# A change to a kernel

A Trainium2 kernel in raw Bass. Each change is traced through the code before it is run; then its result is given, and at the end why.

## The inputs

From the reference program:

~~~python
D_MODEL = 1024
BATCH = 1
SEQ = 512
DEPTH = 1
N_META = 16
SSM_WIDTH = D_MODEL // 2
SSM_GROUP = 16
SSM_GROUPS = SSM_WIDTH // SSM_GROUP
SSM_STATE = 64
MLSTM_WIDTH = D_MODEL // 2
MLSTM_HEADS = 4
MLSTM_HEAD_DIM = MLSTM_WIDTH // MLSTM_HEADS
MLSTM_CHUNK = 64
QK_CONV = 4
FFN_DIM = 2816
FFN_CONV = 3
NORM_EPS = 1e-6
PAD_LOG_INPUT_GATE = -1e4
IN_WIDTHS = (SSM_WIDTH, MLSTM_WIDTH, MLSTM_WIDTH, MLSTM_WIDTH, MLSTM_WIDTH, MLSTM_HEADS, MLSTM_HEADS, D_MODEL, D_MODEL)
IN_SPLITS = tuple(int(s) for s in np.cumsum(IN_WIDTHS)[:-1])
N_IN = int(sum(IN_WIDTHS))
HEAD_DIM = 64
N_HEADS = D_MODEL // HEAD_DIM
N_MOBA = N_HEADS // 4
N_FOX = (N_HEADS - N_MOBA) // 2
N_DIL = N_HEADS - N_MOBA - N_FOX
N_ALIBI = N_MOBA + N_DIL
MOBA_BLOCK = 256
MOBA_TOPK = 3
MOBA_QCHUNK = 32
FOX_QBLOCK = 128
DIL_PAIRS = ((128, 1), (512, 4), (2048, 16))
DIL_BLOCK = 128
D_FF = 4 * D_MODEL
QKV_COLS = 3 * D_MODEL
FOX_GATE_COLS = N_FOX * HEAD_DIM
W_MOBA = N_MOBA * HEAD_DIM
EPS = 1e-6
def setup_inputs(seed=0):
    out = dict(first_inputs(seed))
    for name, value in second_inputs(seed + 1).items():
        if name != "x":
            out[name + "_2"] = value
    return out
def setup_inputs(seed=0):
    import zlib
    import numpy as np
    out = dict(_drawn_inputs(seed))
    spreads = {}
    factors = {'g_mix_post': 3.292,
     'ssm_lambda_re': 8.0,
     'b_qk_conv': 4.444,
     'g_head_norm': 3.896,
     'g_ffn_pre': 3.214,
     'g_ffn_post': 4.757,
     'b_ffn_conv': 4.746,
     'attn_norm_2': 5.109,
     'b_forget_2': 3.489,
     'q_gain_2': 8.0,
     'k_gain_2': 8.0,
     'out_gain_2': 6.346,
     'mlp_norm_2': 4.356}
    for name, (base, spread) in spreads.items():
        noise = np.random.default_rng([zlib.crc32(name.encode()), seed]).standard_normal(out[name].shape)
        drawn = base * np.exp(spread * noise) if base else spread * noise
        out[name] = __import__('jax').numpy.asarray(drawn.astype(out[name].dtype))
    for name, factor in factors.items():
        out[name] = (out[name] * factor).astype(out[name].dtype)
    return out
~~~

## The kernel

This version passes the check below. Parts that the changes do not touch are left out, as marked.

~~~python
import math
from contextlib import contextmanager
import concourse.bass as bass
import numpy as np
from concourse import mybir
P = 128
D_MODEL = 1024
KT = D_MODEL // P
# ... lines 9 to 14 stand in the diff
STEP = 4
CHUNKS = T1 // STEP
SEG = CHUNKS // 2
# ... lines 18 to 20 left out
N_MOBA, N_FOX = 4, 6
# ... lines 22 to 27 left out
FOX_TILES = (2, 3, 4)
# ... lines 29 to 37 left out
U_U, U_GATES, U_Q, U_K, U_V, U_O, U_GA = 0, 4, 5, 9, 13, 17, 21
U_GLU = U_GA + 16
U_MERGE = U_GLU + 2
U_OUT = U_MERGE + KT
# ... lines 42 to 69 left out
        self.eng, self.steps, self.n, self.shift, self.last = eng, steps, {}, {}, None
# ... lines 71 to 75 left out
    def do(self, ins, sem=None):
        sem = sem or self.steps
        ins.then_inc(sem, 1)
        self.n[sem.name] = self.n.get(sem.name, 0) + 1
        self.last = (sem, self.value(sem))
# ... lines 81 to 85 left out
        before = dict(self.n)
# ... lines 87 to 91 left out
        for sem, k in per_trip.items():
# ... lines 93 to 100 left out
def build(nc, w_units, x_t, cols_in, consts_in, sel_in, ssm_b_in, ssm_c_in, alibi_in, dil_in, out):
# ... lines 102 to 104 left out
    def fixed(name, shape, dt=fp32):
# ... lines 106 to 109 left out
        at = place[0]
        place[0] += size
        return at
    def at(name, shape, where, dt=fp32):
# ... lines 114 to 119 left out
    hhi = fixed("h_hi", [KT, T1], f32r)
    hlo = fixed("h_lo", [KT, T1], f32r)
    Z2 = region(tile528)
    sq = [fixed(f"sq{j}", [T1]) for j in range(2)]
    acc = fixed("acc", [T1])
    rs = fixed("rs", [T1])
# ... lines 126 to 129 left out
    small = fixed("small", [500])
# ... lines 131 to 133 left out
    R = region(16 * T1 * 4 + 3 * 4 * T1 * 4)
# ... lines 135 to 144 left out
    ybhi = at("yb_hi", [HEADS1, T1], Z2, f32r)
    yblo = at("yb_lo", [HEADS1, T1], Z2 + 4 * T1 * 4, f32r)
    ysum = at("y_sum", [KT, T1], Z2)
    u = at("u", [CT, 4, CHUNKS], Zu)
    ya = at("y_a", [CT, T1], Zu)
    Wm = at("w_mlstm", [1360], Zu)
    num = at("num", [T1], Zu + 5440)
# ... lines 152 to 164 left out
    G = at("gates", [2 * KT, T1], R)
    og = at("o_gate", [HEADS1, T1], R + 16 * T1 * 4)
    yahi = at("ya_hi", [CT, T1], R + 20 * T1 * 4, f32r)
    yalo = at("ya_lo", [CT, T1], R + 24 * T1 * 4, f32r)
    fahi = at("ffn_hi", [KT, SEQ], R, f32r)
    falo = at("ffn_lo", [KT, SEQ], R + 16384, f32r)
    gp = [at(f"gate_pad{j}", [T1 + 2], R + 32768 + 2144 * j) for j in range(2)]
    cg = [at(f"gate_conv{j}", [SEQ], R + 37056 + 2048 * j) for j in range(2)]
    tup = [at(f"up{j}", [SEQ], R + 41152 + 2048 * j) for j in range(2)]
# ... lines 174 to 191 left out
    identr = at("ident_r", [P], Zv, f32r)
    maskr = at("mask_qk_r", [P], Zv + 512, f32r)
    dilr = at("dil_mask_r", [2, SEQ], Zv + 1024, f32r)
# ... lines 195 to 200 left out
    PS = nc.alloc_psum_tensor("ps", [P, 8, 512], fp32)
    sems = {}
    def sem(name):
        if name not in sems:
            sems[name] = nc.alloc_semaphore(name)
        return sems[name]
    raw_in = [sem(f"raw_in{j}") for j in range(RING)]
    hi_ready, lo_ready = sem("hi_ready"), sem("lo_ready")
    unit_done, evacuated = sem("unit_done"), sem("evacuated")
# ... lines 210 to 212 left out
    def sm(name):
        j = PAIRS * SLOTS.index("ni" if name == "ai" else name)
        return small[:, j:j + PAIRS]
    r2c = small[:, 0:20]
    esel = small[:, 300:300 + KT]
    nm, rsum, rinv = (small[:, 32 + 8 * j:40 + 8 * j] for j in range(3))
    gms, gy, gtmp = (small[:, 64 + 16 * j:76 + 16 * j] for j in range(3))
    def col(name, j=0, n=1, p0=0, p1=P):
# ... lines 221 to 226 stand in the diff
        return t.bitcast(fp32)
    def c_at(j):
# ... lines 229 to 231 left out
    QB = [(0, 0), (2, 0), (0, 128), (1, 0)]
    T_ORDER = (1, 3, 0, 2)
    block = nc.Block()
    with block as block:
# ... lines 236 to 263 left out
        def _(act):
# ... lines 265 to 274 left out
            def squares(norm, src, first_wait):
                for m in range(KT):
                    first_wait(m)
                    if m == 0:
                        act.wait_ge(sem("rs_ready"), norm)
                        A.do(dn.activation(acc[:, 0:src(0).shape[-1]], src(0), ACT.Square), sem("sq_ready"))
                    else:
                        if m >= 3:
                            act.wait_ge(sem("sq_added"), 6 * POST.index(norm) + m - 2)
                        A.do(dn.activation(sq[m % 2][:, 0:src(m).shape[-1]], src(m), ACT.Square), sem("sq_ready"))
            def tile_square(norm, m, src):
                if m == 0 and norm:
                    act.wait_ge(sem("rs_ready"), norm)
                if m >= 2:
                    act.wait_ge(sem("tile_summed"), (KT - 1) * PRE.index(norm) + m - 1)
                A.do(dn.activation(sq[m % 2][:, 0:src.shape[-1]], src, ACT.Square), sem("tile_sq"))
            def rsqrt(norm, n):
                act.wait_ge(sem("ms_ready"), norm + 1)
                A.do(dn.activation(acc[:, 0:n], rs[:, 0:n], ACT.Abs_reciprocal_sqrt), sem("rsqrt_ready"))
# ... lines 294 to 341 left out
            def conv_taps(m):
# ... lines 343 to 350 left out
                for k in range(1, 4):
                    if k == 3:
                        act.wait_ge(sem("tap_added"), 3 * m + 1)
                    A.do(dn.activation(sq[k % 2][:, 0:T1 - k], src[:, 0:T1 - k], ACT.Identity,
                                       scale=col("w_qk", 8 * (3 - k) + m)), sem("tap_ready"))
# ... lines 356 to 377 left out
            def mlstm_num(h):
                act.wait_ge(sem("nd_mm"), h + 1)
                if h:
                    act.wait_ge(sem("yb_lo"), h)
                A.do(dn.activation(two(acc[:, :]), PS[:, 6:8, 0:HALF], ACT.Square), sem("densq_ready"))
                A.do(dn.activation(two(num[:, :]), PS[:, 4:6, 0:HALF], ACT.Copy))
                A.do(dn.activation(two(sq[0][:, :]), PS[:, 4:6, 0:HALF], ACT.Square), sem("numsq_ready"))
            def mlstm_out(h):
# ... lines 386 to 392 stand in the diff
                    rsqrt(0, T1)
# ... lines 394 to 428 left out
                if n == K_AFTER:
                    act.wait_ge(sem("k_mm"), 1)
                    A.do(dn.activation(kst[:, :, :], PS[:, 4, :].rearrange("p (a b) -> p a b", a=CT), ACT.Copy), sem("k_out"))
                    act.wait_ge(sem("kz"), 1)
                    A.fence()
                    for s in range(STEP):
                        for g in range(4):
                            k = 32 * (STEP - s)
                            A.do(dn.activation(kblk[32 * s:32 * s + 32, :, g, 32 * s:P], kst[32 * g:32 * g + 32, :, 0:k],
                                               ACT.Copy), sem("k_ready") if g == 3 else None)
# ... lines 439 to 444 left out
                if n in VT_AFTER:
# ... lines 446 to 448 left out
                    A.do(dn.activation(vs[:, 0:4, P * j:P * j + P], PS[:, 6, :].rearrange("p (a b) -> p a b", a=4), ACT.Copy))
                    A.do(dn.activation(vs[0:16, 4, P * j:P * j + P], PS[0:16, 7, 0:P], ACT.Copy), sem("vs_ready"))
# ... lines 451 to 457 stand in the diff
                        A.do(dn.activation(yahi[:, j, :], ya[:, j, :], ACT.Copy), sem("ya_hi"))
                if n >= U_GA - 1:
# ... lines 460 to 466 stand in the diff
                split_hi(n + LOOK)
# ... lines 468 to 498 stand in the diff
                A.do(dn.activation(dst, tup[f % 2][:, :], ACT.Copy), sem("fa_hi"))
# ... lines 500 to 506 stand in the diff
                act.wait_ge(sem("conv2_ready"), rf + (f + 1))
# ... lines 508 to 565 left out
            def exps(i, hh):
# ... lines 567 to 570 left out
                for t in T_ORDER:
                    act.wait_ge(sem("max_ready"), 4 * h + BANK_DONE[t])
                    bank, c = QB[t]
# ... lines 574 to 584 left out
                act.wait_ge(sem("attn_done"), b // HD)
# ... lines 586 to 610 left out
            A.do(dn.activation(kbr[:, :], kbias[:, :], ACT.Copy), sem("bias_hi"))
            split_hi(gate_unit(1) + LOOK)
            split_hi(gate_unit(2) + LOOK)
            for j in range(3):
                act.wait_ge(evacuated, gate_unit(j) + 1)
                A.do(dn.activation(sgf[:, j, :], sgf[:, j, :], ACT.Sigmoid), sem("sgf_ready"))
            for i in range(1, KT):
                last = i == KT - 1
# ... lines 619 to 625 left out
                if last:
                    moba_gain(1)
                split_hi(qk_unit(i, 0) + LOOK)
                if i == KT - 3:
# ... lines 630 to 635 stand in the diff
                if i == KT - 2:
# ... lines 637 to 643 left out
            qk_rsqrt(KT - 1, 1)
# ... lines 645 to 650 stand in the diff
            split_hi(U_OA + 5)
# ... lines 652 to 659 left out
            for j in range(KB):
                act.wait_ge(sem("yt_mm"), KA + j + 1)
                A.do(dn.activation(ydhi[:, j, :], PS[:, 2 + j, :], ACT.Identity, scale=col("out_gain", KA + j)), sem("y2_hi"))
            for m in range(KT):
# ... lines 664 to 668 left out
                A.do(dn.activation(hhi[:, m, 0:SEQ], x[:, m, META:T1], ACT.Identity, scale=col("mlp_norm", m)), sem("h4_hi"))
                A.do(dn.activation(sqm[m][:, :], x[:, m, META:T1], ACT.Square), sem("tile_sq"))
# ... lines 671 to 697 left out
        def _(dve):
            Dv = Order(dve, dve_steps)
            v = nc.vector
            M, A_, S_ = ALU.mult, ALU.add, ALU.subtract
# ... lines 702 to 708 left out
            def tt(o, a, b, op, s=None):
                Dv.do(v.tensor_tensor(o, a, b, op), s)
            def ts(o, a, s1, s2, op0, op1=None, s=None):
                if op1 is None:
                    Dv.do(v.tensor_scalar(o, a, s1, None, op0), s)
                else:
                    Dv.do(v.tensor_scalar(o, a, s1, s2, op0, op1), s)
# ... lines 716 to 723 stand in the diff
                dve.wait_ge(sem("rsqrt_ready"), norm + 1)
                newton(rs[:, 0:n], acc[:, 0:n], sq[0][:, 0:n], rs[:, 0:n], sem("rs_ready"))
                Dv.fence()
            def newton(ms, y, tmp, dst, s=None):
                stt(tmp, y, -0.5, y, M, M)
# ... lines 729 to 736 left out
            Dv.do(v.memset(small[:, 490:491], EPS), sem("eps_set"))
# ... lines 738 to 855 left out
            def rotate(t, sg, back):
# ... lines 857 to 859 left out
                c0 = sg * SEG
# ... lines 861 to 897 left out
            def mlstm_probs(h):
# ... lines 899 to 902 left out
                for j, (bank, c) in {1: (5, 0), 2: (4, 0), 3: (4, 272), 4: (4, 416)}.items():
                    k = min(P, S_LEN[j])
                    w = Wm[0:k, S_OFF[j]:S_OFF[j] + S_LEN[j]]
                    stt(w, PS[0:k, bank, c:c + S_LEN[j]], sc, w, M, M, sem("p_ready") if j == 4 else None)
            def mlstm_den(h):
                dve.wait_ge(sem("densq_ready"), h + 1)
                Dv.fence()
                tt(acc[:, :], acc[:, :], sq[1][:, :], ALU.max, sem("den_used"))
                Dv.fence()
                ts(acc[:, :], acc[:, :], EPS, 1e-36, M, A_)
            def mlstm_out(h):
                dve.wait_ge(sem("ss_mm"), h + 1)
                Dv.fence()
                stt(two(acc[:, :]), PS[:, 4:6, 0:HALF], 1.0 / P, two(acc[:, :]), M, A_, sem("z_ready"))
                dve.wait_ge(sem("sd_ready"), h + 1)
                newton(acc[:, :], sq[1][:, :], sq[0][:, :], acc[:, :])
                Dv.fence()
                dve.wait_ge(sem("numsq_ready"), h + 1)
# ... lines 921 to 929 stand in the diff
                    rstd(0, T1)
# ... lines 931 to 934 left out
                if n == Y_AFTER[-1] + 1:
                    for j in range(CT):
                        dve.wait_ge(sem("ya_hi"), j + 1)
                        tt(yalo[:, j, :], ya[:, j, :], f32(yahi[:, j, :]), S_, sem("ya_lo"))
# ... lines 939 to 950 left out
                elif n < U_V:
                    if n == U_K:
                        dve.wait_ge(sem("c_ready"), STEP + 1)
                    tt(two(qk[:, n - U_Q, :]), pair(s), two(rs[:, :]), M, evacuated)
                elif n < U_O:
# ... lines 956 to 958 left out
                    if j == 3:
# ... lines 960 to 968 stand in the diff
                    discretise_1()
# ... lines 970 to 983 left out
                if n >= U_GA - 1:
                    h, k = divmod(n - (U_GA - 1), 4)
                    if h < HEADS1:
                        (lambda h: None, mlstm_probs, mlstm_den, mlstm_out)[k](h)
# ... lines 988 to 1006 stand in the diff
                    s = (U_MERGE + j) % 2
# ... lines 1008 to 1027 stand in the diff
                    if m < KT:
                        tt(ysum[:, m, 0:n], ysum[:, m, 0:n], rs[:, 0:n], M)
                    if m:
                        dve.wait_ge(sem(hi), m)
                        stt(hlo[:, m - 1, 0:n], x[:, m - 1, c0:T1], col(pre, m - 1), f32(hhi[:, m - 1, 0:n]), M, S_, sem(lo))
                    if m < KT:
# ... lines 1034 to 1042 stand in the diff
                tt(tup[f % 2][:, :], tup[f % 2][:, :], cg[f % 2][:, :], M, sem("fa_pre"))
            def ffn_lo(f, rf, fl, rfl):
                dve.wait_ge(sem("fa_hi"), rf + (f + 1))
                pick = (slice(None), slice(fl, fl + 1) if isinstance(rfl, int) else bass.ds(rfl + fl, 1), slice(None))
                tt(falo[pick].rearrange("p a b -> p (a b)"), tup[f % 2][:, :],
                   f32(fahi[pick].rearrange("p a b -> p (a b)")), S_, sem("fa_lo"))
            def ffn_pair(s, r, f, rf, fl, rfl):
# ... lines 1050 to 1060 stand in the diff
                if fl:
                    ffn_lo(f - 1, rf, fl - 1, rfl)
# ... lines 1063 to 1069 stand in the diff
                    ffn_pair(s0 + 2 * q, 0, f0 + q, 0, q, 0)
                with Dv.loop(tiles // 2 - 1, {lo_ready: 4, evacuated: 4, sem("fa_pre"): 2, sem("fa_lo"): 2}) as i:
# ... lines 1072 to 1125 left out
            def qk_norm(i, w):
                dve.wait_ge(sem("qrs_ready"), 2 * i + w + 1)
                Dv.fence()
                newton(sq[w][:, 0:SEQ], (acc, rows)[w][:, 0:SEQ], qtmp[:, :], sq[w][:, 0:SEQ])
                Dv.fence()
                if i >= 2:
                    dve.wait_ge(sem("qk_mm"), 2 * (i - 1))
                stt((qa, ka)[w][i % 2][:, :], qr[w][:, :], col(("q_gain", "k_gain")[w], i), sq[w][:, 0:SEQ], M, M,
                    sem("aug_ready"))
# ... lines 1135 to 1157 left out
                   rinv[:, 4 * hh:4 * hh + 4].unsqueeze(2).to_broadcast([P, 4, HD]), M, sem("attn_done"))
# ... lines 1159 to 1169 left out
            def fox_gate(m):
# ... lines 1171 to 1173 left out
                bank = qk_unit(0, 0 if m == FOX_TILES[-1] else 1) % 2
# ... lines 1175 to 1179 left out
            def out_part(m):
                n = U_OA + m
                dve.wait_ge(unit_done, n + 1)
                tt(x[:, m, META:T1], x[:, m, META:T1], PS[:, n % 2, :], A_, evacuated)
# ... lines 1184 to 1199 left out
            for i in range(1, KT):
                last = i == KT - 1
# ... lines 1202 to 1220 left out
                qk_ms(i, 0)
                split_lo(qk_unit(i, 1) + LOOK)
# ... lines 1223 to 1229 stand in the diff
            qk_ms(KT - 1, 1)
# ... lines 1231 to 1264 stand in the diff
            for j in range(KB):
                dve.wait_ge(sem("y2_hi"), KA + j + 1)
                stt(ydlo[:, j, :], PS[:, 2 + j, :], col("out_gain", KA + j), f32(ydhi[:, j, :]), M, S_, sem("y2_lo"))
            def h4_lo(m):
                dve.wait_ge(sem("h4_hi"), m + 1)
                stt(hlo[:, m, 0:SEQ], x[:, m, META:T1], col("mlp_norm", m), f32(hhi[:, m, 0:SEQ]), M, S_, sem("h4_lo"))
            for j in range(KT // 2):
# ... lines 1272 to 1274 left out
                for o in range(2):
                    m = 2 * j + o
                    tt(x[:, m, META:T1], x[:, m, META:T1], PS[:, OB_BANK[n % 2] + o, :], A_, evacuated if o else sem("x3_even"))
# ... lines 1278 to 1324 left out
        def _(pool):
# ... lines 1326 to 1328 left out
            M, A_, S_ = ALU.mult, ALU.add, ALU.subtract
            def tt(o, a, b, op, s=None):
                Po.do(g.tensor_tensor(o, a, b, op), s)
            def post_norm(norm, n):
                for m in range(1, KT - 1):
                    pool.wait_ge(sem("sq_ready"), KT * POST.index(norm) + m + 1)
                    Po.fence()
                    tt(acc[:, 0:n], acc[:, 0:n], sq[m % 2][:, 0:n], A_, sem("sq_added"))
# ... lines 1337 to 1362 left out
            for j in range(STEP):
# ... lines 1364 to 1375 left out
                tt(dn_, t3[2], t3[3], S_, sem("c_step"))
            pool.wait_ge(sem("bt_mm"), 2 * CT)
            Po.do(g.memset(kblk[:, :, :, :], 0.0), sem("kz"))
            for m in range(2 * HEADS1):
                for k in range(1, 4):
                    pool.wait_ge(sem("tap_ready"), 3 * m + k)
                    Po.fence()
                    tt(cv[m % 2][:, k:T1], cv[m % 2][:, k:T1], sq[k % 2][:, 0:T1 - k], A_, sem("tap_added"))
# ... lines 1384 to 1388 left out
            for h in range(HEADS1):
                pool.wait_ge(sem("bc_done"), h + 1)
                if h:
                    pool.wait_ge(sem("nd_mm"), h)
                Po.fence()
# ... lines 1394 to 1400 stand in the diff
                    src, dst = gp[f % 2], cg[f % 2]
                    w = [col("ffn_conv", 4 * f + k) for k in range(4)]
# ... lines 1403 to 1405 left out
                    Po.do(g.tensor_scalar(dst[:, :], src[:, META:META + SEQ], w[0], w[3], M, A_))
# ... lines 1407 to 1414 left out
            pool.wait_ge(sem("yb_lo"), HEADS1)
# ... lines 1416 to 1433 left out
        def _(pe):
            mm = nc.tensor.matmul
            def unit(s, r, xhi, xlo, outs, ready=None, base=0, blocks=None, last_of_unit=True, after=None):
                blocks = blocks or [(k, k) for k in range(KT)]
                for b, (kw, kx) in enumerate(blocks):
                    if ready is not None:
                        pe.wait_ge(ready, base + kx + 1)
                    w = slice(kw * P, kw * P + P)
                    for a, (wt, xt) in enumerate(((whi, xhi), (whi, xlo), (wlo, xhi))):
                        for o, c0, n in outs:
                            ins = mm(o, wt[:, s % RING, w], xt[:, kx, c0:c0 + n], start=(b == 0 and a == 0),
                                     stop=(b == len(blocks) - 1 and a == 2))
                    if last_of_unit and b == len(blocks) - 1:
                        ins.then_inc(unit_done, 1)
                    if after is not None:
                        after(b)
# ... lines 1450 to 1452 left out
                    pe.wait_ge(evacuated, r + (s - 1))
# ... lines 1454 to 1461 stand in the diff
            def post_stat(norm, n):
                pe.wait_ge(sem("sq_added"), 6 * (POST.index(norm) + 1))
                column_sums(n, acc, True, False)
                pe.wait_ge(sem("sq_ready"), KT * (POST.index(norm) + 1))
                column_sums(n, sq[1], False, True).then_inc(sem("stat_mm"), 1)
            def tile_sum(norm, n, m):
                pe.wait_ge(sem("tile_sq"), KT * PRE.index(norm) + m + 1)
                column_sums(n, sqm[m] if norm == 5 else sq[m % 2], m == 0, m == KT - 1).then_inc(sem("tile_summed" if m < KT - 1 else "stat_mm"), 1)
# ... lines 1470 to 1481 left out
            def b_transposes(ri):
# ... lines 1483 to 1485 left out
                for t in range(CT):
                    if ri:
                        pe.wait_ge(sem("bt_copied"), t + 1)
                    for g in range(4):
                        c = 32 * (4 * t + g)
                        for s in range(STEP):
                            q = 32 * (STEP - 1 - s)
                            ins = mm(PS[q:q + 32, 4 + t, P * g:P * g + P], b_pow[s][:, ri, c:c + 32], ident, start=True, stop=True,
                                     tile_position=(0, q))
# ... lines 1495 to 1518 left out
            def ssm_kernel():
# ... lines 1520 to 1522 left out
                for t in range(CT):
                    for g in range(4):
                        q = slice(32 * g, 32 * g + 32)
                        c = slice(32 * (4 * t + g), 32 * (4 * t + g) + 32)
                        mm(PS[q, 4, P * t:P * t + 32], ident[:, q], dmat[:, t, :], start=True, stop=True,
                           tile_position=(0, 32 * g))
# ... lines 1529 to 1533 left out
            def ssm_out(t):
# ... lines 1535 to 1541 left out
                for s in range(STEP):
                    c0 = CHUNKS * (s % 2)
                    for term in range(3):
                        for g in range(4):
# ... lines 1546 to 1550 left out
                            ins = mm(PS[q, 4 + s // 2, c0:c0 + CHUNKS], lhs, rhs, start=(term == 0), stop=(term == 2),
                                     skip_group_check=True, tile_position=(0, 32 * g))
# ... lines 1553 to 1598 left out
            def mlstm_norm(h):
                pe.wait_ge(sem("numsq_ready"), h + 1)
                for k in range(2):
                    ins = mm(PS[:, 4 + k, 0:HALF], ones, sq[0][:, HALF * k:HALF * k + HALF], start=True, stop=True)
                ins.then_inc(sem("ss_mm"), 1)
            pe.wait_ge(sem("consts_in"), 16)
            for n in range(U_GLU):
                begin(n)
# ... lines 1607 to 1613 stand in the diff
                    b_transposes(B_AFTER.index(n))
# ... lines 1615 to 1624 left out
                if n >= U_GA - 1:
                    h, k = divmod(n - (U_GA - 1), 4)
# ... lines 1627 to 1629 left out
            pe.wait_ge(sem("den_used"), HEADS1)
# ... lines 1631 to 1644 stand in the diff
            pe.wait_ge(sem("ya2_lo"), CT)
            for s in (U_MERGE, U_MERGE + 1):
                branch(s, 0)
            for s in range(U_MERGE + 2, U_OUT):
                begin(s)
# ... lines 1650 to 1672 stand in the diff
            s0, f0 = U_FFN, 0
# ... lines 1674 to 1696 left out
            def wide(s, r=0, ready=None, norm=None):
                begin(s, r)
                unit(s, r, hhi, hlo, [(PS[:, s % 2, :], 0, SEQ)], ready,
                     after=(lambda b: tile_sum(norm, SEQ, b)) if norm else None)
# ... lines 1701 to 1706 left out
            def qk_stat(i, w):
                pe.wait_ge(sem("qsq_ready"), 2 * i + w + 1)
                mm(PS[:, qk_unit(i, w) % 2, :], blk64, sq[w][:, 0:SEQ], start=True, stop=True).then_inc(sem("qstat_mm"), 1)
            def scores(i):
                pe.wait_ge(sem("aug_ready"), 2 * i + 2)
                pe.wait_ge(sem("bias_lo"), 2)
# ... lines 1713 to 1738 stand in the diff
                        for hh in range(2):
                            r = rows_of[hh]
                            ins = mm(PS[:, 2 + 3 * hh + bank, c:c + w], qa[i % 2][r, P * t:P * t + P], ka[i % 2][r, 0:w],
                                     start=False, stop=True, skip_group_check=True, tile_position=(64 * hh, 0))
                    ins.then_inc(sem("qk_mm"), 1)
            def p_transposes(i, hh):
                h = 2 * i + hh
                b = 2 + 3 * hh
                for t in T_ORDER:
                    bank, c = QB[t]
# ... lines 1749 to 1753 left out
            def values(i, hh):
# ... lines 1755 to 1759 left out
                for t in range(4):
                    bank, c = QB[t]
# ... lines 1762 to 1780 left out
            def out_part(m):
                s = U_OA + m
                begin(s)
                unit(s, 0, hhi, hlo, [(PS[:, s % 2, :], 0, SEQ)], sem("y2_lo") if m == 0 else None, 0,
                     [(k, k) for k in range(KA)])
# ... lines 1786 to 1793 left out
            for i in range(1, KT):
                last = i == KT - 1
# ... lines 1796 to 1802 left out
                if last:
                    group_tile(1)
                if i >= 2:
# ... lines 1806 to 1815 stand in the diff
                wide(qk_unit(i, 1))
                if last:
# ... lines 1818 to 1822 left out
            pe.wait_ge(sem("qms_ready"), 2 * KT - 1)
# ... lines 1824 to 1839 stand in the diff
            pe.wait_ge(sem("attn_done"), HEADS2)
# ... lines 1841 to 1866 left out
def kernel(x, meta_tokens, g_mix_pre, g_mix_post, w_in, b_gates, ssm_lambda_re, ssm_lambda_im, ssm_b_re, ssm_b_im,
# ... lines 1868 to 1872 left out
    def unit(w, m, k0=0, n=KT):
        t = np.zeros((P, KT, P), np.float32)
        t[:, :n] = w[P * k0:P * (k0 + n), P * m:P * m + P].reshape(n, P, P).transpose(1, 0, 2)
        return t.reshape(P, KT * P)
    w1, w2 = np.asarray(w_in)[0], np.asarray(w_in_2)[0]
    c0 = SSM_W + 4 * 512
# ... lines 1879 to 1892 left out
    for tiles in FFN_CHUNKS:
# ... lines 1894 to 1971 left out
~~~

## The check

Each version is built for the chip and then run in the instruction-level simulator with its race detector on. The run must end, and the outputs must be finite and agree with the reference within bounds. A version can fail by a data race, a semaphore race, a deadlock, NaN or inf, wrong values, a read of memory that it has not written, or a refusal by the build. The simulator fills memory that was never written with NaN and refuses most reads of bytes that still belong to an earlier tile.

## Change 1, to the kernel above

~~~diff
--- before.py
+++ after.py
@@ -9,6 +9,9 @@
 SEQ, META = 512, 16
 T1 = SEQ + META
 HALF = T1 // 2
+T0 = 12
+TW = T1 - T0
+TH = TW // 2
 SSM_W, SSM_GROUP, SSM_STATE = 512, 16, 64
 PAIRS = SSM_W // SSM_GROUP // 2
 CT = SSM_W // P
@@ -221,6 +224,8 @@
         return cols[p0:p1, COL[name] + j:COL[name] + j + n]
     def pair(slot):
         return PS[:, 2 * slot:2 * slot + 2, 0:HALF]
+    def late(slot):
+        return PS[:, 2 * slot:2 * slot + 2, 0:TH]
     def two(t):
         return t.rearrange("p (a b) -> p a b", a=2)
     def f32(t):
@@ -386,7 +391,7 @@
                 act.wait_ge(sem("z_ready"), h + 1)
                 A.do(dn.activation(sq[1][:, :], acc[:, :], ACT.Abs_reciprocal_sqrt), sem("sd_ready"))
                 act.wait_ge(sem("yb_pre"), h + 1)
-                A.do(dn.activation(ybhi[:, h, :], num[:, :], ACT.Copy), sem("yb_hi"))
+                A.do(dn.activation(ybhi[:, h, T0:T1], num[:, T0:T1], ACT.Copy), sem("yb_hi"))
             for n in range(U_GLU):
                 split_hi(n + LOOK)
                 if n == 0:
@@ -451,7 +456,7 @@
                 if U_O <= n < U_GA:
                     j = n - U_O
                     act.wait_ge(evacuated, n + 1)
-                    A.do(dn.activation(og[:, j, :], og[:, j, :], ACT.Sigmoid), sem("og_ready"))
+                    A.do(dn.activation(og[:, j, T0:T1], og[:, j, T0:T1], ACT.Sigmoid), sem("og_ready"))
                 if n == Y_AFTER[-1]:
                     act.wait_ge(sem("ya_ready"), CT)
                     for j in range(CT):
@@ -460,7 +465,7 @@
                     h, k = divmod(n - (U_GA - 1), 4)
                     if n >= U_GA:
                         act.wait_ge(evacuated, n + 1)
-                        A.do(dn.activation(G[:, n - U_GA, :], G[:, n - U_GA, :], ACT.Sigmoid), sem("g_ready"))
+                        A.do(dn.activation(G[:, n - U_GA, T0:T1], G[:, n - U_GA, T0:T1], ACT.Sigmoid), sem("g_ready"))
                     if h < HEADS1:
                         (mlstm_weights, lambda h: None, mlstm_num, mlstm_out)[k](h)
             for n in range(U_GLU, U_MERGE):
@@ -468,31 +473,31 @@
             act.wait_ge(unit_done, U_MERGE)
             for m in range(CT):
                 s = (U_GLU + m // 2) % 2
-                view = pair(s) if m % 2 == 0 else PS[:, 4 + 2 * s:6 + 2 * s, 0:HALF]
+                view = late(s) if m % 2 == 0 else late(2 + s)
                 if m >= 2:
                     act.wait_ge(sem("ya2_pre"), m - 1)
-                A.do(dn.activation(two(sq[m % 2][:, :]), view, ACT.Sigmoid), evacuated if m % 2 else sem("glu_sg"))
+                A.do(dn.activation(two(sq[m % 2][:, T0:T1]), view, ACT.Sigmoid), evacuated if m % 2 else sem("glu_sg"))
             for m in range(CT):
                 act.wait_ge(sem("ya2_pre"), m + 1)
-                A.do(dn.activation(yahi[:, m, :], ya[:, m, :], ACT.Copy), sem("ya2_hi"))
+                A.do(dn.activation(yahi[:, m, T0:T1], ya[:, m, T0:T1], ACT.Copy), sem("ya2_hi"))
             act.wait_ge(sem("s_mm"), HEADS1)
             act.dma_start(x[:, :, :], x_t.rearrange("p (a b) -> p a b", a=KT)).then_inc(sem("x_again"), 16)
             with A.loop(2, {hi_ready: 4, sem("mg_hi"): 4}) as i:
                 for j in range(4):
                     split_hi(U_MERGE + j + LOOK, i * 4)
                     act.wait_ge(sem("mg_pre"), i * 4 + (j + 1))
-                    A.do(dn.activation(hhi[:, bass.ds(i * 4 + j, 1), :].rearrange("p a b -> p (a b)"),
-                                       sq[j % 2][:, :], ACT.Copy), sem("mg_hi"))
+                    A.do(dn.activation(hhi[:, bass.ds(i * 4 + j, 1), T0:T1].rearrange("p a b -> p (a b)"),
+                                       sq[j % 2][:, T0:T1], ACT.Copy), sem("mg_hi"))
             A.do(dn.activation(small[:, 481:482], small[:, 490:491], ACT.Abs_reciprocal_sqrt))
             with A.loop(2, {hi_ready: 4}) as i:
                 for j in range(4):
                     split_hi(U_OUT + j + LOOK, i * 4)
-            squares(1, lambda m: ysum[:, m, :], lambda m: act.wait_ge(evacuated, U_OUT + m + 1))
-            rsqrt(1, T1)
+            squares(1, lambda m: ysum[:, m, 0:TW], lambda m: act.wait_ge(evacuated, U_OUT + m + 1))
+            rsqrt(1, TW)
             for m in range(KT):
                 act.wait_ge(sem("x1_ready"), m + 1)
-                A.do(dn.activation(hhi[:, m, :], x[:, m, :], ACT.Identity, scale=col("g_ffn_pre", m)), sem("h2_hi"))
-                tile_square(2, m, x[:, m, :])
+                A.do(dn.activation(hhi[:, m, 0:TW], x[:, m, T0:T1], ACT.Identity, scale=col("g_ffn_pre", m)), sem("h2_hi"))
+                tile_square(2, m, x[:, m, T0:T1])
             def ffn_hi(f, rf, fl, rfl):
                 act.wait_ge(sem("fa_pre"), rf + (f + 1))
                 dst = fahi[:, fl, :] if isinstance(rfl, int) else fahi[:, bass.ds(rfl + fl, 1), :].rearrange("p a b -> p (a b)")
@@ -500,7 +505,7 @@
             def ffn_pair(s, r, f, rf, fl, rfl):
                 split_hi(s + LOOK, r)
                 if f == 0:
-                    rsqrt(2, T1)
+                    rsqrt(2, TW)
                 if fl:
                     ffn_hi(f - 1, rf, fl - 1, rfl)
                 split_hi(s + 1 + LOOK, r)
@@ -630,6 +635,7 @@
                     group_squares(0)
                 if i == KT - 2:
                     group_squares(1)
+                A.do(dn.activation(small[:, 481:482], small[:, 490:491], ACT.Exp))
                 exps(i - 1, 0)
                 exps(i - 1, 1)
                 qk_rsqrt(i, 0)
@@ -645,6 +651,7 @@
             pt_copy(KT - 2, 1)
             split_hi(U_OA + 2)
             split_hi(U_OA + 3)
+            A.do(dn.activation(small[:, 481:482], small[:, 490:491], ACT.Exp))
             exps(KT - 1, 0)
             exps(KT - 1, 1)
             split_hi(U_OA + 4)
@@ -716,8 +723,8 @@
             def stt(o, a, sc, b, op0, op1, s=None):
                 Dv.do(v.scalar_tensor_tensor(out=o, in0=a, scalar=sc, in1=b, op0=op0, op1=op1), s)
             def rstd(norm, n):
-                shape = (lambda t: two(t[:, :])) if n == T1 else (lambda t: t[:, 0:SEQ])
-                sums = PS[:, 4:6, 0:HALF] if n == T1 else PS[:, 4, :]
+                shape = (lambda t: two(t[:, 0:n])) if n != SEQ else (lambda t: t[:, 0:SEQ])
+                sums = PS[:, 4:6, 0:n // 2] if n != SEQ else PS[:, 4, :]
                 dve.wait_ge(sem("stat_mm"), norm + 1)
                 Dv.fence()
                 ts(shape(rs), sums, 1.0 / D_MODEL, EPS, M, A_, sem("ms_ready"))
@@ -921,9 +928,9 @@
                 tt(num[:, :], num[:, :], acc[:, :], M)
                 Dv.fence()
                 dve.wait_ge(sem("og_ready"), h + 1)
-                stt(num[:, :], num[:, :], col("g_head", h), og[:, h, :], M, M, sem("yb_pre"))
+                stt(num[:, T0:T1], num[:, T0:T1], col("g_head", h), og[:, h, T0:T1], M, M, sem("yb_pre"))
                 dve.wait_ge(sem("yb_hi"), h + 1)
-                tt(yblo[:, h, :], num[:, :], f32(ybhi[:, h, :]), S_, sem("yb_lo"))
+                tt(yblo[:, h, T0:T1], num[:, T0:T1], f32(ybhi[:, h, T0:T1]), S_, sem("yb_lo"))
             for n in range(U_GLU):
                 split_lo(n + LOOK)
                 if n == 0:
@@ -960,9 +967,9 @@
                         dve.wait_ge(sem("vt_mm"), 1)
                     tt(two(vT[j][:, :]), pair(s), two(rs[:, :]), M, evacuated)
                 elif n < U_GA:
-                    tt(two(og[:, n - U_O, :]), pair(s), two(rs[:, :]), M, evacuated)
+                    tt(two(og[:, n - U_O, T0:T1]), late(s), two(rs[:, T0:T1]), M, evacuated)
                 else:
-                    tt(two(G[:, n - U_GA, :]), pair(s), two(rs[:, :]), M, evacuated)
+                    tt(two(G[:, n - U_GA, T0:T1]), late(s), two(rs[:, T0:T1]), M, evacuated)
                 if n == 0:
                     step_sizes()
                 if n == 1:
@@ -988,19 +995,19 @@
             for n in range(U_GLU, U_MERGE):
                 split_lo(n + LOOK)
             for m in range(CT):
-                tt(ya[:, m, :], f32(yahi[:, m, :]), f32(yalo[:, m, :]), A_)
+                tt(ya[:, m, T0:T1], f32(yahi[:, m, T0:T1]), f32(yalo[:, m, T0:T1]), A_)
                 if m % 2:
                     dve.wait_ge(evacuated, U_GLU + m // 2 + 1)
                 else:
                     dve.wait_ge(sem("glu_sg"), m // 2 + 1)
                 Dv.fence()
-                tt(ya[:, m, :], ya[:, m, :], sq[m % 2][:, :], M, sem("ya2_pre"))
+                tt(ya[:, m, T0:T1], ya[:, m, T0:T1], sq[m % 2][:, T0:T1], M, sem("ya2_pre"))
             for m in range(CT):
                 dve.wait_ge(sem("ya2_hi"), m + 1)
-                tt(yalo[:, m, :], ya[:, m, :], f32(yahi[:, m, :]), S_, sem("ya2_lo"))
+                tt(yalo[:, m, T0:T1], ya[:, m, T0:T1], f32(yahi[:, m, T0:T1]), S_, sem("ya2_lo"))
             Dv.n[evacuated.name] += U_MERGE - U_GLU
             def gslice(k):
-                return two(G[:, bass.ds(k, 1), :].rearrange("p a b -> p (a b)"))
+                return two(G[:, bass.ds(k, 1), T0:T1].rearrange("p a b -> p (a b)"))
             dve.wait_ge(sem("g_ready"), 2 * KT)
             with Dv.loop(2, {lo_ready: 4, evacuated: 4, sem("mg_pre"): 4, sem("mg_lo"): 4, dve_steps: 4}) as i:
                 for j in range(4):
@@ -1008,20 +1015,20 @@
                     split_lo(U_MERGE + j + LOOK, i * 4)
                     dve.wait_ge(unit_done, i * 4 + (U_MERGE + j + 1))
                     Dv.fence()
-                    tt(two(sq[j % 2][:, :]), pair(s), gslice(i * 4 + j), M)
-                    tt(two(num[:, :]), PS[:, 4 + 2 * s:6 + 2 * s, 0:HALF], gslice(i * 4 + (KT + j)), M, evacuated)
+                    tt(two(sq[j % 2][:, T0:T1]), late(s), gslice(i * 4 + j), M)
+                    tt(two(num[:, T0:T1]), late(2 + s), gslice(i * 4 + (KT + j)), M, evacuated)
                     Dv.fence()
-                    tt(sq[j % 2][:, :], sq[j % 2][:, :], num[:, :], A_, sem("mg_pre"))
+                    tt(sq[j % 2][:, T0:T1], sq[j % 2][:, T0:T1], num[:, T0:T1], A_, sem("mg_pre"))
                     dve.wait_ge(sem("mg_hi"), i * 4 + (j + 1))
-                    one = (slice(None), bass.ds(i * 4 + j, 1), slice(None))
-                    tt(hlo[one].rearrange("p a b -> p (a b)"), sq[j % 2][:, :],
+                    one = (slice(None), bass.ds(i * 4 + j, 1), slice(T0, T1))
+                    tt(hlo[one].rearrange("p a b -> p (a b)"), sq[j % 2][:, T0:T1],
                        f32(hhi[one].rearrange("p a b -> p (a b)")), S_, sem("mg_lo"))
             with Dv.loop(2, {lo_ready: 4, evacuated: 4}) as i:
                 for j in range(4):
                     split_lo(U_OUT + j + LOOK, i * 4)
                     dve.wait_ge(unit_done, i * 4 + (U_OUT + j + 1))
-                    Dv.do(v.tensor_copy(two(ysum[:, bass.ds(i * 4 + j, 1), :].rearrange("p a b -> p (a b)")),
-                                        pair((U_OUT + j) % 2)), evacuated)
+                    Dv.do(v.tensor_copy(two(ysum[:, bass.ds(i * 4 + j, 1), 0:TW].rearrange("p a b -> p (a b)")),
+                                        late((U_OUT + j) % 2)), evacuated)
             def residual(norm, gain, n, c0, ready, hi, lo, pre):
                 rstd(norm, n)
                 for m in range(KT + 1):
@@ -1034,9 +1041,7 @@
                         Dv.fence()
                         stt(x[:, m, c0:T1], ysum[:, m, 0:n], col(gain, m), x[:, m, c0:T1], M, A_, sem(ready))
             dve.wait_ge(sem("x_again"), 16)
-            residual(1, "g_mix_post", T1, 0, "x1_ready", "h2_hi", "h2_lo", "g_ffn_pre")
-            for j in range(2):
-                Dv.do(v.memset(gp[j][:, 0:2], 0.0))
+            residual(1, "g_mix_post", TW, T0, "x1_ready", "h2_hi", "h2_lo", "g_ffn_pre")
             def ffn_mul(f, rf):
                 dve.wait_ge(sem("gl_ready"), rf + (f + 1))
                 Dv.fence()
@@ -1050,11 +1055,11 @@
                 p = f % 2
                 split_lo(s + LOOK, r)
                 if f == 0:
-                    rstd(2, T1)
+                    rstd(2, TW)
                 dve.wait_ge(unit_done, r + (s + 1))
                 if f >= 2:
                     dve.wait_ge(sem("conv2_ready"), rf + (f - 1))
-                tt(two(gp[p][:, 2:T1 + 2]), pair(s % 2), two(rs[:, :]), M, evacuated)
+                tt(two(gp[p][:, T0 + 2:T1 + 2]), late(s % 2), two(rs[:, 0:TW]), M, evacuated)
                 if fl:
                     ffn_mul(f - 1, rf)
                 split_lo(s + 1 + LOOK, r)
@@ -1063,7 +1068,7 @@
                 dve.wait_ge(unit_done, r + (s + 2))
                 if f >= 2:
                     dve.wait_ge(sem("fa_lo"), rf + (f - 1))
-                tt(tup[p][:, :], PS[:, 2 * ((s + 1) % 2), :], rs[:, META:T1], M, evacuated)
+                tt(tup[p][:, :], PS[:, 2 * ((s + 1) % 2), :], rs[:, META - T0:TW], M, evacuated)
             s0, f0 = U_FFN, 0
             for c, tiles in enumerate(FFN_CHUNKS):
                 for q in range(2):
@@ -1223,7 +1228,8 @@
                 if i == KT - 2:
                     group_norm(1, 0, 2)
                 qk_evac(i, 1)
-                qk_norm(i, 0)
+                if not last:
+                    qk_norm(i, 0)
             fox_gate(4)
             for m in range(4):
                 y_lo(m)
@@ -1231,34 +1237,35 @@
             y_lo(4)
             pt_copy(KT - 2, 0)
             pt_copy(KT - 2, 1)
+            qk_norm(KT - 1, 0)
             qk_norm(KT - 1, 1)
             split_lo(U_OA + 2)
             out_part(0)
             split_lo(U_OA + 3)
             attn_out(KT - 2, 0)
             attn_out(KT - 2, 1)
+            out_part(1)
             maxima(KT - 1, 0)
             maxima(KT - 1, 1)
-            out_part(1)
             split_lo(U_OA + 4)
             out_part(2)
             split_lo(U_OA + 5)
+            out_part(3)
             pt_copy(KT - 1, 0)
             pt_copy(KT - 1, 1)
-            out_part(3)
             split_lo(U_OA + 6)
+            out_part(4)
             attn_out(KT - 1, 0)
             attn_out(KT - 1, 1)
-            out_part(4)
             split_lo(U_OA + 7)
-            out_part(5)
-            out_part(6)
             group_ms(2, 3)
             group_norm(2, 2, 3)
             Dv.fence()
             a, b = GROUPS[2]
             for t in range(4):
                 ts(yq[:, t, a:b], yq[:, t, a:b], gms[:, 8 + t:9 + t], 0.0, M, A_, sem("dil_scaled"))
+            out_part(5)
+            out_part(6)
             out_part(7)
             split_lo(U_OB)
             split_lo(U_OB + 1)
@@ -1394,7 +1401,7 @@
                 for j in range(5):
                     k = min(P, S_LEN[j])
                     tt(Wm[0:k, S_OFF[j]:S_OFF[j] + k], sq[0][0:k, P * j:P * j + k], mask_st[0:k, 0:k], A_, sem("diag_done"))
-            post_norm(1, T1)
+            post_norm(1, TW)
             s0, f = U_FFN, 0
             for tiles in FFN_CHUNKS:
                 for q in range(tiles):
@@ -1454,8 +1461,11 @@
             def halves(s, b0=None):
                 b = 2 * (s % 2) if b0 is None else b0
                 return [(PS[:, b + h, 0:HALF], HALF * h, HALF) for h in range(2)]
+            def late_halves(s, b0=None, c0=T0):
+                b = 2 * (s % 2) if b0 is None else b0
+                return [(PS[:, b + h, 0:TH], c0 + TH * h, TH) for h in range(2)]
             def column_sums(n, src, start, stop):
-                outs = [(4, 0, HALF), (5, HALF, HALF)] if n == T1 else [(4, 0, SEQ)]
+                outs = [(4, 0, n // 2), (5, n // 2, n // 2)] if n != SEQ else [(4, 0, SEQ)]
                 for b, c0, k in outs:
                     ins = mm(PS[:, b, 0:k], ones, src[:, c0:c0 + k], start=start, stop=stop)
                 return ins
@@ -1607,7 +1617,7 @@
                 if n == 0:
                     unit(n, 0, hhi, hlo, halves(n), sem("h1_lo"), after=lambda b: tile_sum(0, T1, b))
                 else:
-                    unit(n, 0, hhi, hlo, halves(n))
+                    unit(n, 0, hhi, hlo, halves(n) if n < U_O else late_halves(n))
                 if 1 <= n <= CT:
                     turn_tokens(n - 1)
                 if n in B_AFTER:
@@ -1631,14 +1641,14 @@
             pe.wait_ge(sem("ya_lo"), CT)
             for n in range(U_GLU, U_MERGE):
                 begin(n)
-                unit(n, 0, yahi, yalo, halves(n), None, 0, [(k, k) for k in range(4)], False)
-                unit(n, 0, yahi, yalo, halves(n, 4 + 2 * (n % 2)), None, 0, [(4 + k, k) for k in range(4)])
+                unit(n, 0, yahi, yalo, late_halves(n), None, 0, [(k, k) for k in range(4)], False)
+                unit(n, 0, yahi, yalo, late_halves(n, 4 + 2 * (n % 2)), None, 0, [(4 + k, k) for k in range(4)])
             pe.wait_ge(sem("yb_lo"), HEADS1)
             def branch(s, b):
                 if b:
-                    unit(s, 0, ybhi, yblo, halves(s, 4 + 2 * (s % 2)), None, 0, [(4 + k, k) for k in range(4)], False)
+                    unit(s, 0, ybhi, yblo, late_halves(s, 4 + 2 * (s % 2)), None, 0, [(4 + k, k) for k in range(4)], False)
                 else:
-                    unit(s, 0, yahi, yalo, halves(s), None, 0, [(k, k) for k in range(4)])
+                    unit(s, 0, yahi, yalo, late_halves(s), None, 0, [(k, k) for k in range(4)])
             for s in (U_MERGE, U_MERGE + 1):
                 begin(s)
                 branch(s, 1)
@@ -1650,23 +1660,23 @@
                 branch(s, 1)
                 branch(s, 0)
             begin(U_OUT)
-            unit(U_OUT, 0, hhi, hlo, halves(U_OUT), sem("mg_lo"))
+            unit(U_OUT, 0, hhi, hlo, late_halves(U_OUT), sem("mg_lo"))
             for n in range(U_OUT + 1, U_OUT + 4):
                 begin(n)
-                unit(n, 0, hhi, hlo, halves(n))
+                unit(n, 0, hhi, hlo, late_halves(n))
             for n in range(U_OUT + 4, U_FFN):
                 begin(n)
-                unit(n, 0, hhi, hlo, halves(n))
-            post_stat(1, T1)
+                unit(n, 0, hhi, hlo, late_halves(n))
+            post_stat(1, TW)
             def ffn_gate(s, r):
                 begin(s, r)
                 if isinstance(r, int) and s == U_FFN:
-                    unit(s, r, hhi, hlo, halves(s), sem("h2_lo"), after=lambda b: tile_sum(2, T1, b))
+                    unit(s, r, hhi, hlo, late_halves(s, c0=0), sem("h2_lo"), after=lambda b: tile_sum(2, TW, b))
                 else:
-                    unit(s, r, hhi, hlo, halves(s))
+                    unit(s, r, hhi, hlo, late_halves(s, c0=0))
             def ffn_up(s, r):
                 begin(s, r)
-                unit(s, r, hhi, hlo, [(PS[:, 2 * (s % 2), :], META, SEQ)])
+                unit(s, r, hhi, hlo, [(PS[:, 2 * (s % 2), :], META - T0, SEQ)])
             def down(s, r, xhi, xlo, o, ready=None, base=0, tiles=KT):
                 begin(s, r)
                 unit(s, r, xhi, xlo, [(o, 0, SEQ)], ready, base, [(k, k) for k in range(tiles)])
@@ -1713,26 +1723,26 @@
                 pe.wait_ge(sem("masks_ready"), 4)
                 pe.wait_ge(sem("dil_low"), 1)
                 rows_of = (slice(0, 64), slice(64, 128))
+                for t in T_ORDER:
+                    bank, c = QB[t]
+                    w = P * (t + 1)
+                    if t == 0 and i:
+                        pe.wait_ge(sem("attn_done"), 2 * i)
+                    for hh in range(2):
+                        if 2 * i + hh < N_MOBA + N_FOX:
+                            mm(PS[:, 2 + 3 * hh + bank, c + w - P:c + w], identr[:, :], maskr[:, :], start=(t != 2), stop=True,
+                               skip_group_check=True)
+                        else:
+                            for k in range(2):
+                                mm(PS[:, 2 + 3 * hh + bank, c:c + w], identr[:, :], dilr[:, k, P * (3 - t):SEQ],
+                                   start=(t != 2 and k == 0), stop=True, skip_group_check=True)
                 for ts in (T_ORDER[:2], T_ORDER[2:]):
-                    if ts[0] == 0 and i:
-                        pe.wait_ge(sem("attn_done"), 2 * i)
                     for t in ts:
                         bank, c = QB[t]
                         w = P * (t + 1)
                         for hh in range(2):
                             mm(PS[:, 2 + 3 * hh + bank, c:c + w], selr[rows_of[hh], i, :], kbr[rows_of[hh], 0:w],
-                               start=(t != 2), stop=True, skip_group_check=True, tile_position=(64 * hh, 0))
-                    for t in ts:
-                        bank, c = QB[t]
-                        w = P * (t + 1)
-                        for hh in range(2):
-                            if 2 * i + hh < N_MOBA + N_FOX:
-                                mm(PS[:, 2 + 3 * hh + bank, c + w - P:c + w], identr[:, :], maskr[:, :], start=False, stop=True,
-                                   skip_group_check=True)
-                            else:
-                                for part in range(2):
-                                    mm(PS[:, 2 + 3 * hh + bank, c:c + w], identr[:, :], dilr[:, part, P * (3 - t):SEQ],
-                                       start=False, stop=True, skip_group_check=True)
+                               start=False, stop=True, skip_group_check=True, tile_position=(64 * hh, 0))
                     for t in ts:
                         bank, c = QB[t]
                         w = P * (t + 1)
@@ -1806,10 +1816,10 @@
                     values(i - 2, 1)
                 if last:
                     group_tile(2)
-                scores(i - 1)
                 if last:
                     group_tile(3)
                 qk_stat(i, 0)
+                scores(i - 1)
                 pe.wait_ge(sem("qms_ready"), 2 * i)
                 if last:
                     pe.wait_ge(sem("yfox_pre"), 2)
@@ -1824,16 +1834,16 @@
             out_part(0)
             values(KT - 2, 0)
             values(KT - 2, 1)
-            scores(KT - 1)
             pe.wait_ge(sem("qms_ready"), 2 * KT)
             out_part(1)
+            scores(KT - 1)
             out_part(2)
+            out_part(3)
             p_transposes(KT - 1, 0)
             p_transposes(KT - 1, 1)
-            out_part(3)
+            out_part(4)
             values(KT - 1, 0)
             values(KT - 1, 1)
-            out_part(4)
             out_part(5)
             out_part(6)
             out_part(7)
~~~

### Trace

1. Hunks in order.
- New T0=12, TW=516, TH=258 and `late(slot)`, which covers banks 2·slot and 2·slot+1, columns 0:258.
- ACT: `ybhi`, `og`, `G`, `sq`, `yahi` and merge `hhi` narrowed to T0:T1. `ysum` and the FFN's `hhi` (`h2_hi`) narrowed to 0:TW.
- ACT: dummy `ACT.Exp` on `small[:, 481:482]` before the `exps` calls.
- DVE: `rstd`, the evacuations, GLU, merge, residual and FFN narrowed. The `gp` memsets are removed.
- DVE: `qk_norm(7,0)` moves behind `pt_copy(KT-2, *)`. The tail `out_part` calls and the group-2 norm are reordered.
- Pool: `post_norm(1, TW)`.
- PE: `late_halves`, `column_sums` on n//2, `ffn_up` at META−T0.
- PE `scores`: masks come first and carry `start`. `qk_stat(i,0)` and `group_tile(3)` now precede `scores(i-1)`, and the tail is reordered.

2. Projection units. For n ≥ 17 PE writes banks b and b+1, columns 0:258, from tokens 12:270 and 270:528. DVE reads `late(s)` against `two(rs[:, T0:T1])`, which is 2×258 starting at token 12, so the halves match. `og` and `G` are written, sigmoided and read only in 12:528. Q, K, V and the SSM inputs (n < 17) still use `halves`, so the recurrences see every token. No unwritten columns arise here.

3. GLU and branches. `late(2 + s)` starts at bank 4+2s, the same banks as `late_halves(n, 4 + 2 * (n % 2))`. m=0 reads `late(s)` and m=1 reads `late(2+s)`. `ya` for 12:528 is rebuilt from `yahi+yalo`, which were written in full. `ybhi` and `yblo` hold 12:528, and `branch` reads exactly that range. In the merge, `one = (slice(None), bass.ds(...), slice(T0, T1))` matches the ACT write of `hhi[..., T0:T1]`, and U_OUT units read c0=12. These match.

4. Can `G[:, bass.ds(k, 1), T0:T1].rearrange("p a b -> p (a b)")` be formed? The middle dimension has count 1, so the merged view is one run of 516 with no jump inside. The values are well defined. Acceptance of a unit dimension whose row step is 528 rests with the builder and stays a small risk. `two` then gives 2×258.

5. Norm 1. `ysum` 0:516 is token 12+c. `squares(1, ...)` takes its width from `src(m).shape[-1]`, so `acc` and `sq` hold 0:516. Pool adds 0:516. `column_sums(516)` uses (4,0,258) and (5,258,258). `rstd` reads `PS[:, 4:6, 0:258]` into `two(rs[:, 0:516])`. `rsqrt(1, TW)` and `newton` use 0:n. The residual pairs `ysum[:, m, 0:516]` with `x[:, m, 12:528]`, and `x` was reloaded in full under `x_again`. The counts of `sq_added` (6) and `sq_ready` (8) are unchanged.

6. FFN. `hhi` column c is token 12+c. The gate unit reads 0:516, and DVE stores to `gp[p][:, 14:530]`, which keeps token t at index t+2. Pool's first tap reads `src[:, 16:528]`, which are tokens 14 onward. A width of three ends at index 530. The lowest index read is 16 and the lowest written is 14, so the removed memset of 0:2 feeds no printed read. `ffn_up` starts at column 4, which is token 16, for 512 columns, ending at 516. `rs[:, 4:516]` matches. The residual stream from there on uses META:T1. Correct values.

7. Were the removed memsets ordering anything? They carried no named semaphore. `Dv.n` counts by itself, and `gp` is written after `rstd(2, TW)`, which waits for `stat_mm`. No wait goes unmet.

8. Score masks. Does a start on a narrow mask leave the rest of the bank wrong? For a MoBA/FoX head the order is t=1 (bank 2, columns 128:256, start), t=3 (bank 1, 384:512, start), t=0 (bank 0, 0:128, start), t=2 (bank 0, 384:512, no start). Per the Trainium skill on PSUM, `first_mm` clears the bits of the whole 2 KiB bank on the written quadrants, and a later matmul overwrites where the bit is clear and adds where it is set. The mask output has 128 partitions, so all quadrants are covered. `selr` with start=False then overwrites 0:128 of bank 2 and adds in 128:256. In bank 0, t=2's columns 128:384 are clear after t=0's start and its 384:512 holds the mask, so both resolve. No start follows any of them.

9. Dilated heads (i ≥ 5): k=0 starts and k=1 adds, over c:c+w. t=2 never starts, and its first write falls on bits that t=0 cleared. The sum has the same terms in another order. `masks_ready` and `dil_low` are waited on before both kinds.

10. Row tiles. `selr` and `qa` for hh use row tile 64·hh and bank 2+3·hh, so the two row tiles never share a bank. The masks use all rows, in PE order. This closes on `tile_position=(64 * hh, 0)` beside `2 + 3 * hh`.

11. The `attn_done` wait now precedes the first group's QK. Is that a cycle? `scores(i-1)` waits for 2(i−1), meaning the heads of pairs up to i−2. PE's `values(i-2,1)` precedes it. For i=7 in the tail it needs 14: `values(KT-2, *)` come first, and DVE runs `attn_out(KT-2, *)` before `maxima(KT-1)`. Banks 1 and 2 still take a write before that wait, as `selr` did. `qk_mm` still rises by 2 per call.

12. `qk_stat(i,0)` before `scores(i-1)`. It waits for `qsq_ready` 2i+1. On ACT nothing but `group_squares` and the dummy lies between `split_hi` and `exps(i-1)`, and `qk_rsqrt(i,0)` follows `exps` directly. If ACT produces the square, it therefore does so before `exps`. Whether DVE evacuates unit (i,0) before `maxima(i-1)` is in lines left out, as is what `group_tile(3)` waits for. This is the main residual deadlock risk.

13. Deferred `qk_norm(7,0)`. It reads `acc` and `sq[0]`, while `qk_ms(7,1)` and `qk_rsqrt(7,1)` by pairing use `sq[1]` and `rows`. The `aug_ready` order stays (7,0), (7,1). `fox_gate(4)` and `y_lo` are partly left out. Only `scores(7)` needs the result, and it comes later still.

14. Tail, by hand. PE runs out0, values(6), out1, scores(7), out2, out3, transposes, out4, values(7), out5, out6, out7. `begin(s)` needs `evacuated` ≥ s−1. out3 needs out1's evacuation, which DVE does before `maxima`. out4 needs out2's, done before `pt_copy`. DVE's out4 waits only for PE's out4, which precedes values(7), and `pt_copy(7)` comes before it on DVE. PE's out7 needs out5's evacuation, now behind the group-2 norm. That norm needs `attn_out(7)`, done earlier, and ACT. `split_lo(+4)` follows `maxima`, and ACT's `split_hi(U_OA + 4)` follows `exps(KT-1, 1)`, which no later unit feeds. No cycle appears in print.

15. Dummy Exp: `small[:, 490:491]` is set once under `eps_set`, and column 481 already serves as a sink. It has [P,1] shapes and SBUF operands, which are legal on ACT.

16. Weighing: the riskiest new access is the mixed-bit accumulation in `scores`, closed by `start=(t != 2)` clearing the whole bank. The narrowing is consistent from producer to consumer. What remains is order in unprinted DVE lines around `qk_stat` and `group_tile(3)`, where a deadlock would be the first failure. The forecast is a pass.

Verdict before the run: it passes the check (chance of passing: 77 in 100).

### Result

The version passed the check. It also gave the right result on a Trainium2 chip.

## Why change 1 passed

A near version failed with a data race:

~~~text
PsumBankConflict: PSUM bank conflict (core 0): PE WRITE(ps) and the earlier PE WRITE(ps) both use PSUM bank 4, partitions 0-31, and nothing orders them: the earlier instruction is PE instruction #5798 and engine PE is only synchronized with PE instructions through #5745. PSUM collision: two Tensor Engine matmuls from different row tiles (stationary operands at SBUF partitions 0 and 64, tiling mode 64x128) write the same PSUM bank quadrant (partitions 0-127 and 0-127) without ordering. The PE array runs different row tiles of one tiling mode concurrently; on trn2 this is NRT error 1004 (PSUM_COLLISION) at 4 or more fp32 columns per matmul and silently wrong sums at 1-2 columns.
[cut]
~~~

From that version to this one (the hunks that bear on the fault; one other is left out):

~~~diff
--- before.py
+++ after.py
@@ -1724,7 +1724,18 @@
                 pe.wait_ge(sem("dil_low"), 1)
                 rows_of = (slice(0, 64), slice(64, 128))
+                for t in T_ORDER:
+                    bank, c = QB[t]
+                    w = P * (t + 1)
+                    if t == 0 and i:
+                        pe.wait_ge(sem("attn_done"), 2 * i)
+                    for hh in range(2):
+                        if 2 * i + hh < N_MOBA + N_FOX:
+                            mm(PS[:, 2 + 3 * hh + bank, c + w - P:c + w], identr[:, :], maskr[:, :], start=(t != 2), stop=True,
+                               skip_group_check=True)
+                        else:
+                            for k in range(2):
+                                mm(PS[:, 2 + 3 * hh + bank, c:c + w], identr[:, :], dilr[:, k, P * (3 - t):SEQ],
+                                   start=(t != 2 and k == 0), stop=True, skip_group_check=True)
                 for ts in (T_ORDER[:2], T_ORDER[2:]):
-                    if ts[0] == 0 and i:
-                        pe.wait_ge(sem("attn_done"), 2 * i)
                     for t in ts:
                         bank, c = QB[t]
@@ -1732,17 +1743,5 @@
                         for hh in range(2):
                             mm(PS[:, 2 + 3 * hh + bank, c:c + w], selr[rows_of[hh], i, :], kbr[rows_of[hh], 0:w],
-                               start=(t != 2), stop=True, skip_group_check=True, tile_position=(64 * hh, 0))
-                    for t in ts:
-                        bank, c = QB[t]
-                        w = P * (t + 1)
-                        for hh, part in ((0, 0), (1, 1), (0, 1), (1, 0)):
-                            r = rows_of[part]
-                            if 2 * i + hh < N_MOBA + N_FOX:
-                                mm(PS[:, 2 + 3 * hh + bank, c + w - P:c + w], identr[r, :], maskr[r, :], start=False, stop=True,
-                                   skip_group_check=True, tile_position=(64 * part, 0))
-                            else:
-                                for k in range(2):
-                                    mm(PS[:, 2 + 3 * hh + bank, c:c + w], identr[r, :], dilr[r, k, P * (3 - t):SEQ],
-                                       start=False, stop=True, skip_group_check=True, tile_position=(64 * part, 0))
+                               start=False, stop=True, skip_group_check=True, tile_position=(64 * hh, 0))
                     for t in ts:
                         bank, c = QB[t]
~~~

The easiest place to break is the mask accumulation in `scores`. The mask matmuls take all rows, `identr[:, :], maskr[:, :]`, with no `tile_position`. The `selr` and `qa` matmuls use row tile `64 * hh` and bank `2 + 3 * hh + bank`: banks 2 to 4 for row 0, banks 5 to 7 for row 64. No bank is therefore shared by two row tiles.

The near version cut each mask into `identr[r, :]` halves over `for hh, part in ((0, 0), (1, 1), (0, 1), (1, 0))`, with `tile_position=(64 * part, 0)` and the bank still chosen by `hh`. For t=1, hh=0 the bank is 4, written by row tile 0 (`selr`, part 0) and then by row tile 64 (part 1). That fits the message's bank 4 and partitions 0 and 64. The exact pair is likely one of these; the message gives only #5798.

The rule, from the message and the PSUM page: different row tiles of one tiling mode may not write one bank quadrant unordered. PE issue order does not suffice.

Masks coming first is also safe. `start=(t != 2)` (with `k == 0` for dilated heads) clears a bank's bits before anything accumulates there, and t=0's start precedes t=2 in bank offset 0.

The token cut is consistent in print: the lowest `gp` index read in a printed line is 16 and the lowest written is 14.

The trace in hindsight. The forecast was right. Step 10 decided it: two row tiles never share a bank, and the masks use all rows. Step 8 adds the correct bit account; its columns 128:256, 384:512, 0:128 and 384:512 recount from `QB`. 

Step 16 ranks the bit accumulation above the row-tile question, while the near version failed on the latter. Steps 11, 12, 13 and 14 rested partly on left-out lines: step 12 on who makes the square, and step 4 on the builder taking the merged view. The pass settles these for the build and simulator, including the feared deadlock around `qk_stat` and `group_tile(3)`. The correct chip result agrees.

To carry over. When row-tiled matmuls are added or split over contraction rows, list the row tile, tiling mode and PSUM bank of each: a bank quadrant written from two row tiles of one tiling mode needs a real ordering or a change that ends the sharing, such as another bank or quadrant for one of them, one row tile for both, or a full-row matmul for the shared term. When `start` moves to a narrower write, check that it still comes first in its bank and covers the quadrants used.
